# A change to a kernel

A Trainium2 kernel in raw Bass. Each change is traced through the code before it is run; then its result is given, and at the end why.

## The inputs

From the reference program:

~~~python
D_MODEL = 2048
BATCH = 1
SEQ = 256
DEPTH = 1
MIX_WIDTH = D_MODEL
HGRN_HEADS = 8
HGRN_KDIM = 128
HGRN_VDIM = MIX_WIDTH // 2 // HGRN_HEADS
HGRN_CHUNK = 64
ATTN_HEADS = 8
ATTN_HEAD_DIM = MIX_WIDTH // 2 // ATTN_HEADS
IDX_HEADS = 16
IDX_DIM = 64
DSA_TOPK = 256
DSA_QBLOCK = 64
N_MEM = 256
CROSS_HEADS = 4
CROSS_HEAD_DIM = 128
CROSS_WIDTH = CROSS_HEADS * CROSS_HEAD_DIM
D_FF = 4 * D_MODEL
EPS = 1e-6
HG_K = HGRN_HEADS * HGRN_KDIM
HG_V = HGRN_HEADS * HGRN_VDIM
ATT_W = ATTN_HEADS * ATTN_HEAD_DIM
SPLIT_SIZES = (HG_K, HG_K, HG_V, HG_V, ATT_W, ATT_W, ATT_W, IDX_HEADS * IDX_DIM, IDX_DIM, IDX_HEADS)
SPLIT_POINTS = tuple(int(p) for p in np.cumsum(SPLIT_SIZES)[:-1])
IN_WIDTH = int(sum(SPLIT_SIZES))
OUT_WIDTH = HG_V + ATT_W
DEPTH_2 = 2
MEM_LEN = 256
HEAD_DIM = 128
MIX_W = D_MODEL
MEM_HEADS = 4
MEM_W = MEM_HEADS * HEAD_DIM
POOL_W = MIX_W - MEM_W
POOL_WINDOWS = (2, 4, 8, 16)
POOL_GROUPS = len(POOL_WINDOWS)
POOL_GC = POOL_W // POOL_GROUPS
def setup_inputs(seed=0):
    out = dict(first_inputs(seed))
    for name, value in second_inputs(seed + 1).items():
        if name != "x":
            out[name + "_2"] = value
    return out
def setup_inputs(seed=0):
    import zlib
    import numpy as np
    out = dict(_drawn_inputs(seed))
    spreads = {}
    factors = {'hgrn_lb_logits': 8.0,
     'hgrn_onorm': 5.572,
     'attn_qnorm': 8.0,
     'attn_knorm': 8.0,
     'norm_cross': 8.0,
     'mem_norm': 8.0,
     'xq_norm': 8.0,
     'xk_norm': 8.0,
     'norm_mlp': 3.155,
     'norm_g_2': 2.871,
     'mem_norm_g_2': 8.0,
     'a_pool_scale_2': 4.517,
     'kv_norm_g_2': 8.0,
     'cmp_pe_2': 6.907}
    for name, (base, spread) in spreads.items():
        noise = np.random.default_rng([zlib.crc32(name.encode()), seed]).standard_normal(out[name].shape)
        drawn = base * np.exp(spread * noise) if base else spread * noise
        out[name] = __import__('jax').numpy.asarray(drawn.astype(out[name].dtype))
    for name, factor in factors.items():
        out[name] = (out[name] * factor).astype(out[name].dtype)
    return out
~~~

## The kernel

This version passes the check below. Parts that the changes do not touch are left out, as marked.

~~~python
from contextlib import ExitStack
import concourse.bass as bass
from concourse import mybir
F32 = mybir.dt.float32
I32 = mybir.dt.int32
F32R = mybir.dt.float32r
ALU = mybir.AluOpType
ACT = mybir.ActivationFunctionType
AX = mybir.AxisListType.X
P = 128
D = 2048
KT = D // P
T = 256
TH = T // P
# ... lines 15 to 18 left out
RING = 4
CHUNK = 2048
UNITS = 4
# ... lines 22 to 27 left out
N_CMP = (T - CMP_LEN) // CMP_STRIDE + 1
# ... lines 29 to 35 left out
def spread(ap, dim, count):
    shape = list(ap.shape)
    shape[dim] = count
    return ap.broadcast_to(shape)
class Gemm:
    def __init__(self, b0, blocks, g0, groups, rows, width):
        self.b0, self.blocks, self.g0, self.groups, self.rows, self.width = b0, blocks, g0, groups, rows, width
        self.units = 8 * blocks // groups
    def made(self, n=0):
        return 8 * self.b0 + self.units * (n + 1)
# ... lines 46 to 65 left out
def build_program(nc, a):
    PLAN = plan_stream()
    ctx = ExitStack()
    with ctx:
        def sb(name, shape, dt=F32):
            return ctx.enter_context(nc.sbuf_tensor(name, shape, dt))
        def sem(name):
            return ctx.enter_context(nc.semaphore(name))
# ... lines 74 to 77 left out
        hT = sb("hT", [P, KT, T])
        x_high = sb("x_high", [P, KT, T], F32R)
        x_low = sb("x_low", [P, KT, T], F32R)
        ring = sb("ring", [P, RING, CHUNK])
        w_high = sb("w_high", [P, UNITS, CHUNK // 2], F32R)
        w_low = sb("w_low", [P, UNITS, CHUNK // 2], F32R)
        scratch = sb("scratch", [P, 6144])
        heads_scratch = sb("heads_scratch", [P, 3072])
        ident = sb("ident", [P, P])
# ... lines 87 to 104 left out
        bank = [ctx.enter_context(nc.psum_tensor(f"bank{i}", [P, 512], F32)) for i in range(8)]
        landed = [sem(f"landed{i}") for i in range(RING)]
        units_used = sem("units_used")
        high_ready = sem("high_ready")
        low_ready = sem("low_ready")
        evacuated = sem("evacuated")
        mix_gain_in = sem("mix_gain_in")
        gains_in = sem("gains_in")
# ... lines 113 to 118 stand in the diff
        pool_order = sem("pool_order")
        dve_order = sem("dve_order")
        act_order = sem("act_order")
        gains_turned = sem("gains_turned")
        gains_ready = sem("gains_ready")
# ... lines 124 to 199 left out
        G_MIX, G_CROSS, G_MEM, G_MLP, G_2A, G_2B, G_M2A, G_M2B = (slice(16 * i, 16 * i + 16) for i in range(8))
        G_KV, G_FINAL = slice(0, 16), slice(16, 32)
        G_POOL, G_LB = slice(32, 44), slice(44, 60)
# ... lines 203 to 211 left out
        tokens = scratch[:, 0:TH * D].rearrange("p (h n) -> p h n", h=TH)
        final_gain = hT[:, 0:8, :].rearrange("p a t -> p (a t)")
        final_last = hT[:, 8:12, :].rearrange("p a t -> p (a t)").rearrange("p (h n) -> p h n", h=TH)
        final_spare = hT[:, 12:14, :].rearrange("p a t -> p (a t)")
# ... lines 216 to 279 left out
        for h in range(12):
            kv = h // 3
            for branch in range(3):
# ... lines 283 to 287 left out
                elif branch == 1:
# ... lines 289 to 300 left out
        operands, x_made = [("mix", 4), ("cross_mem", 4), ("mem0", 4), ("mix_y", 4), ("cross", 4),
# ... lines 302 to 317 left out
        FIRST_COLS = 512
        FIRST_LOW = 2
        LEAD = 6
        LAG = 3
        TURN_UNITS = 2
# ... lines 323 to 329 stand in the diff
        HID = ("cmp_hid_k", "cmp_hid_v")
        UNBROKEN = ("down0", "down1", "down2")
        NSA_Y = ((24, 36), (28, 40), (32, 44), (48, 52))
        H_TURN_AFTER = (11, 13, 14, 16, 18, 20, 21, 22)
        IDX_SQUARE_STEP, IDX_ROOT_STEP = 10, 14
# ... lines 335 to 355 left out
        def _(sp):
            x_rows = a["x"].rearrange("a (h p) n -> p (a h) n", p=P)
            mem_rows = a["mem"].rearrange("a (h p) n -> p (a h) n", p=P)
            mem2_rows = a["mem_2"].rearrange("a (h p) n -> p (a h) n", p=P)
            sp.dma_start(tokens[:, :, 0:FIRST_COLS], x_rows[:, :, 0:FIRST_COLS]).then_inc(tokens_in, 16)
            def load_other_gains():
                row = 0
                for name, n, view in (("kv_norm_g_2", 16, "(r c) -> r c"), ("final_g_2", 16, "(r c) -> r c"),
# ... lines 364 to 367 left out
                    sp.dma_start(gain_rows[row:row + n, 1, :], rows).then_inc(gains_rest_in, 16)
                    row += n
                sp.dma_start(gain_rows[0:64, 2, :], a["cmp_pe_2"].rearrange("i l d -> (i l) d")).then_inc(gains_rest_in, 16)
            def stream(name, source):
                g = PLAN[name]
                def block_of(n, b, more):
                    for j in range(4):
                        need = 8 * b + 2 * j - 2 * RING + 2
# ... lines 376 to 385 stand in the diff
                peel = g.blocks if g.blocks < 3 or name == "out0" else int(g.b0 == 0)
                for n in range(peel):
                    block_of(n, g.b0 + n, 0)
                if peel < g.blocks:
                    with sp.Fori(0, g.blocks - peel) as i:
                        block_of(i + peel, g.b0 + peel, i * 8)
# ... lines 392 to 401 left out
            def load_memory():
                sp.wait_ge(hg_done, 4)
                sp.dma_start(tokens, mem_rows).then_inc(tokens_in, 16)
# ... lines 405 to 408 left out
            def load_second_memory():
                sp.wait_ge(rows_turned, 16)
                sp.dma_start(tokens, mem2_rows).then_inc(tokens_in, 16)
            stream("cross_v", columns(a["wv_x"].rearrange("l k n -> (l k) n"), 0))
            stream("mem_k0", columns(w_mem[0:D, :], 0))
            stream("mem_v0", columns(w_mem[0:D, :], 512))
            stream("mix_out", columns(a["w_out"].rearrange("l k n -> (l k) n"), 0))
            stream("cross_q", columns(a["wq_x"].rearrange("l k n -> (l k) n"), 0))
            stream("mem_k1", columns(w_mem[D:2 * D, :], 0))
            stream("mem_v1", columns(w_mem[D:2 * D, :], 512))
# ... lines 419 to 425 left out
            sp.wait_ge(norm_sums, 3)
            sp.dma_start(pos_i[:, :], a["positions_2"]).then_inc(misc_in, 16)
            sp.dma_start(cmp_w2[:, :, :, :], a["cmp_w2_2"].rearrange("i (k p) d -> p i k d", p=P)).then_inc(misc_in, 16)
# ... lines 429 to 435 left out
            out0_part = columns(w_out2[0:D, :], 0)
# ... lines 437 to 453 left out
            sp.wait_ge(h_turned, 8)
            sp.wait_ge(x_ready, x_made["nsa"] + 4)
            sp.dma_start(final_gain, spread(a["final_g_2"].rearrange("(o n) -> o n", o=1), 0, P)).then_inc(final_gain_in, 16)
            stream("out1", columns(w_out2[D:2 * D, :], 0))
            out_rows = a["out"].rearrange("a (h p) n -> p (a h) n", p=P)
            for piece, h in ((0, 0), (0, 1), (1, 0)):
                cols = slice(1024 * piece, 1024 * piece + 1024)
                sp.wait_ge(final_rows[h], piece + 1)
                sp.dma_start(out_rows[:, h, cols], tokens[:, h, cols]).then_inc(out_stored, 16)
            sp.wait_ge(out_stored, 64)
        @block.gpsimd
        def _(pool):
            count = [0]
            def then(ins):
                count[0] += 1
                ins.then_inc(pool_order, 1)
                pool.wait_ge(pool_order, count[0])
# ... lines 471 to 473 left out
            then(pool.memset(ident[:, :], 0.0))
            select(ident[:, :], [[-1, P]], 0, 1, ALU.not_equal, 1.0)
# ... lines 476 to 497 left out
            def low_parts(name):
                g = PLAN[name]
                pieces = 4 if name in BESIDE_CHAINS else 2
                def block_of(b, more, more_blocks=False):
                    for u in range(8):
                        r0, rows = g.unit(u)
                        n = rows * g.width // pieces
                        if name in HID and u % 2:
                            pool.wait_ge(hid_low, 4 * HID.index(name) + u // 2 + 1)
                            pool.wait_ge(low_ready, 8 * b + u)
                            pool.sem_inc(low_ready, 1)
                            continue
                        if 8 * b + u < FIRST_LOW and g.b0 == 0 and not more_blocks:
                            pool.wait_ge(low_ready, u + 1)
                            continue
                        if name not in UNBROKEN and 8 * b + u > 0:
                            pool.wait_ge(low_ready, 8 * b + u + more)
                        pool.wait_ge(high_ready, 8 * b + u + 1 + more)
                        for k in range(pieces):
                            part = slice(k * n, k * n + n)
                            first = r0 * g.width + k * n
                            last = pool.tensor_tensor(w_low[:, u % UNITS, part], ring[:, u // 2, first:first + n],
                                                      w_high[:, u % UNITS, part], ALU.subtract)
                        last.then_inc(low_ready, 1)
                peel = g.blocks if g.blocks < 3 else int(g.b0 == 0)
                for n in range(peel):
                    block_of(g.b0 + n, 0)
                if peel < g.blocks:
                    with pool.Fori(0, g.blocks - peel) as i:
                        block_of(g.b0 + peel, i * 8, True)
# ... lines 528 to 530 left out
        def _(pe):
# ... lines 532 to 534 left out
            def parts(u, g):
                rows = g.unit(u)[1]
                return (w[:, u % UNITS, 0:rows * g.width].rearrange("p (k n) -> p k n", k=rows)
                        for w in (w_high, w_low))
# ... lines 539 to 545 left out
            def features_unit(g, b, u, pair, x, first, of, more=0):
                pe.wait_ge(low_ready, 8 * b + u + 1 + more)
                wh, wl = parts(u, g)
                r0, rows = g.unit(u)
                for k in range(rows):
                    kt = first + r0 + k
                    for f in range(g.width // P):
                        cols = slice(f * P, f * P + P)
                        mm = accumulate(pair[f // 2][:, (f % 2) * T:(f % 2) * T + T],
                                        (wh[:, k, cols], wl[:, k, cols]), x(kt),
                                        start=(kt == 0 and f % 2 == 0), stop=(kt == of - 1))
                mm.then_inc(units_used, 1)
            def tokens_unit(g, b, u, pair, x, first, of, more=0):
                pe.wait_ge(low_ready, 8 * b + u + 1 + more)
                wh, wl = parts(u, g)
                r0, rows = g.unit(u)
                for k in range(rows):
                    kt = first + r0 + k
                    xh, xl = x(kt)
                    for h in range(TH):
                        t = slice(h * P, h * P + P)
# ... lines 567 to 569 left out
            def narrow_unit(g, b, u, pair, x, first, of):
                pe.wait_ge(low_ready, 8 * b + u + 1)
# ... lines 572 to 580 left out
            def product(name, unit, x, made=None, ready=x_ready, sums=None, begun=0, sums_at=7):
                g = PLAN[name]
                def block_of(n, more, more_groups, wait):
                    group_free(g.g0 + n, more_groups)
                    for u in range(8):
# ... lines 586 to 589 left out
                        unit(g, g.b0 + n, u, pair_of(g.g0 + n), x, 4 * (u // 2), KT, more)
                peel = g.blocks if g.blocks < 4 else (begun if made is None else 2)
                for n in range(begun, peel):
                    block_of(n, 0, 0, made is not None and n == 0)
                if peel < g.blocks:
                    with pe.Fori(0, (g.blocks - peel) // 2) as i:
                        for q in range(2):
# ... lines 597 to 603 stand in the diff
                pe.wait_ge(gains_in, 5 * 16)
                pe.wait_ge(gains_rest_in, 10 * 16)
                pe.wait_ge(gains_ready, 1)
                pe.transpose(bank[4][:, 0:P], gain_rows[:, 0, :], ident[:, :])
                pe.transpose(bank[4][:, P:P + 65], gain_rows[0:65, 1, :], ident[0:65, 0:65])
                pe.transpose(bank[4][:, 2 * P:2 * P + 64], gain_rows[0:64, 2, :], ident[0:64, 0:64])\
                  .then_inc(gains_turned, 1)
            turned = [0]
            def turn_row(n):
                m = turned[0]
                if m >= 3:
                    pe.wait_ge(rows_kept, m - 2)
                for c in range(2):
                    for h in range(TH):
                        mm = pe.transpose(bank[5 + m % 3][:, c * T + h * P:c * T + h * P + P],
# ... lines 619 to 627 stand in the diff
                mm = pe.matmul(bank[4][:, 0:T], ones[:, :], squares[:, 0:T], start=True, stop=True, skip_group_check=True)
                for h in range(TH if columns else 0):
                    mm = pe.matmul(bank[4][:, T + 2 * h:T + 2 * h + 2], squares[:, h * P:h * P + P], ones[:, 0:2],
                                   start=False, stop=True, skip_group_check=True)
                mm.then_inc(norm_sums, 1)
# ... lines 633 to 639 left out
            def scores(n):
# ... lines 641 to 643 left out
                elif n >= 2:
# ... lines 645 to 652 left out
            def turn_probs(n):
# ... lines 654 to 657 left out
                for h in range(TH):
                    for s in range(TH):
                        w = min(P, (N_CMP if it.widths == CMP else it.widths[h]) - s * P)
                        if w > 0:
                            c = turned_col(s, h)
                            mm = pe.transpose(bank[6][0:w, c:c + P], probs[:, n % DEEP, h, s * P:s * P + w],
                                              ident[:, :])
# ... lines 665 to 684 left out
            def one_unit(name, k):
# ... lines 686 to 693 left out
                unit(g, g.b0 + n, u, pair_of(g.g0 + n), operand, 4 * (u // 2), KT)
# ... lines 695 to 713 left out
                        pe.wait_ge(evacuated, PLAN["nsa_qm"].g0 + 1)
                    attend_step(which, which[0] + n)
                for name, k in trail:
                    one_unit(name, k)
            g = PLAN["hgrn_qf"]
# ... lines 719 to 732 stand in the diff
                pe.wait_ge(hg_dve, 4)
                qs, fs = hg_tiles(hg)
                for t in range(4):
                    mm = pe.matmul(bank[4 + hg][:, t * P:t * P + P], fs[:, t * P:t * P + P], qs[:, t * P:t * P + P],
                                   start=True, stop=True)
# ... lines 738 to 752 left out
            for n in range(2):
                group_free(g.g0 + n)
                for u in range(8):
                    tokens_unit(g, g.b0 + n, u, pair_of(g.g0 + n), operand, 4 * (u // 2), KT)
# ... lines 757 to 759 left out
            with pe.Fori(0, 4) as i:
                for q in range(2):
                    group_free(g.g0 + q, i * 2)
                    for u in range(8):
                        features_unit(g, g.b0 + q, u, pair_of(g.g0 + q), operand, 4 * (u // 2), KT, i * 16)
# ... lines 765 to 768 left out
            for u in range(8):
                narrow_unit(g, g.b0, u, pair_of(g.g0), operand, 4 * (u // 2), KT)
# ... lines 771 to 789 left out
            def index_logits(n):
# ... lines 791 to 794 left out
                elif n:
                    pe.wait_ge(idx_relu, n - 1)
                b = bank[idx_bank(n)]
                r = slice(64 * (n % 2), 64 * (n % 2) + 64)
# ... lines 799 to 803 left out
            for n, beside in enumerate(side_by_side(BESIDE_INDEX, HGRN_OUT_STEPS + IDX_STEPS)):
# ... lines 805 to 810 left out
                if n == 5:
                    pe.wait_ge(evacuated, PLAN["idx_tail"].g0 + 1)
                    for h in range(TH):
                        mm = pe.transpose(bank[4][:, 16 * h:16 * h + 16], idx_w_rows[:, h * P:h * P + P],
                                          ident[64:80, 64:80])
# ... lines 816 to 846 left out
            for u in range(8):
# ... lines 848 to 851 left out
                features_unit(g, g.b0, u, pair_of(g.g0), operand, 4 * (u // 2), KT)
# ... lines 853 to 859 left out
            for u in range(8):
                if u % 2 == 0:
                    group_free(g.g0 + u // 2)
                features_unit(g, g.b0, u, pair_of(g.g0 + u // 2), lambda kt: operand(CROSS_Y + kt), 0, 4)
            def add_down_rows(j, pair):
                for f in range(4):
                    for h in range(TH):
                        col = (f % 2) * T + h * P
                        pe.matmul(pair[f // 2][:, col:col + P], down_rows[:, h, (4 * j + f) * P:(4 * j + f) * P + P],
                                  ident[:, :], start=False, stop=False, skip_group_check=True)
            def turn_up(n):
                pe.wait_ge(hidden_squared, 2 * n + 1)
                pe.wait_ge(hidden_ready, n + 1)
                for f in range(4):
                    for h in range(TH):
                        col = (f % 2) * T + h * P
                        mm = pe.transpose(bank[5 + f // 2][:, col:col + P], up_rows[:, h, f * P:f * P + P], ident[:, :])
                mm.then_inc(hidden_turned, 1)
            def turn_down(j):
# ... lines 879 to 881 left out
                for f in range(4):
                    for h in range(TH):
                        col = (f % 2) * T + h * P
                        mm = pe.transpose(bank[5 + f // 2][:, col:col + P],
                                          down_rows[:, h, (4 * j + f) * P:(4 * j + f) * P + P], ident[:, :])
                mm.then_inc(down_turned, 1)
            for part in range(4):
                g = PLAN[f"up{part}"]
                for n in range(4):
                    group_free(g.g0 + n)
                    for u in range(8):
# ... lines 893 to 896 left out
                        tokens_unit(g, g.b0 + n, u, pair_of(g.g0 + n), operand, 4 * (u // 2), KT)
# ... lines 898 to 900 left out
                for n in range(4):
                    group_free(g.g0 + n)
                    last = part == 3 and n == 3
                    for u in range(8):
# ... lines 905 to 908 left out
                        (features_unit if last else tokens_unit)(g, g.b0 + n, u, pair_of(g.g0 + n), hidden_tile,
# ... lines 910 to 920 left out
            for u in range(8):
# ... lines 922 to 925 left out
                features_unit(g, g.b0, u, pair_of(g.g0 + j),
# ... lines 927 to 937 left out
            for c, name in enumerate(HID):
# ... lines 939 to 942 left out
                for u in range(8):
                    pe.wait_ge(low_ready, 8 * g.b0 + u + 1)
                    wh, wl = parts(u, g)
                    for k in range(4):
                        l = 4 * u + k
                        cols = slice(4 * N_CMP * l, 4 * N_CMP * l + P)
                        xh, xl = (zpe(c, part)[:, cols] for part in range(2))
# ... lines 950 to 952 left out
            def turn_hidden():
                pe.wait_ge(hid_act, 2)
                pe.wait_ge(rope_angle, 1)
                for c in range(2):
                    for m in range(2):
                        n = 64 * (2 * c + m)
                        mm = pe.transpose(bank[6][:, n:n + 4 * N_CMP], hid_rows[:, c, m * P:m * P + P],
                                          ident[0:4 * N_CMP, 0:4 * N_CMP])
# ... lines 961 to 971 left out
            def turn_gates():
                pe.wait_ge(evacuated, PLAN["nsa_gate"].g0 + 1)
                pe.wait_ge(norm_root, 5)
                for h in range(TH):
                    mm = pe.transpose(bank[4][:, 36 * h:36 * h + 36], gate_rows[:, h * P:h * P + P], ident[0:36, 0:36])
                mm.then_inc(gates_turned, 1)
            def turn_h(i):
# ... lines 979 to 982 left out
                for k in range(4):
                    mm = pe.transpose(bank[4][:, k * P:k * P + P], hT[:, 4 * (i // 2) + k, (i % 2) * P:(i % 2) * P + P],
                                      ident[:, :])
# ... lines 986 to 997 left out
        def _(act):
            count = [0]
            def then(ins):
                count[0] += 1
                ins.then_inc(act_order, 1)
                act.wait_ge(act_order, count[0])
            made = [0]
            gemm_of = {b: g for g in PLAN.values() for b in range(g.b0, g.b0 + g.blocks)}
            last_unit = 8 * len(gemm_of)
# ... lines 1007 to 1013 stand in the diff
                act.activation(w_high[:, u % UNITS, 0:n], ring[:, u // 2, r0 * g.width:r0 * g.width + n], ACT.Copy)\
                   .then_inc(high_ready, 1)
            def high(count):
                for k in range(made[0], min(made[0] + count, last_unit)):
                    high_unit(gemm_of[k // 8], k // 8, k % 8)
                made[0] += count
            def high_parts(name, root=None, but_last=False, sums_at=7, begun=0):
# ... lines 1021 to 1030 left out
                if turns >= 2:
                    with act.Fori(0, turns) as i:
                        for u in range(first, first + 8):
                            high_unit(g, g.b0 + u // 8, u % 8, i * 8)
# ... lines 1035 to 1043 left out
            def flat_h(t):
                return hT[:, t:t + 4, :].rearrange("p a t -> p (a t)")
            def square(c, squares):
                act.activation(squares[:, c * 1024:c * 1024 + 1024], flat_h(4 * c), ACT.Square).then_inc(norm_squares, 1)
            def h_high_parts(slot, cols, t0, n):
                for t in range(t0, t0 + n):
                    last = act.activation(x_high[:, t, :], hT[:, t, :], ACT.Copy,
                                          scale=gains[:, slot, cols.start + t:cols.start + t + 1])
                last.then_inc(h_high, 1)
            def norm_turn(name, slot, cols, squares=scratch, freed=0, begun=0):
                g = PLAN[name]
                high_parts(name, but_last=True, begun=begun)
                for u in range(8):
# ... lines 1057 to 1059 left out
                    elif u == 0:
                        act.wait_ge(evacuated, g.g0 + 3)
                    if 0 <= u - freed < 6:
                        h_high_parts(slot, cols, 2 * (u - freed), 2)
# ... lines 1064 to 1068 left out
                h_high_parts(slot, cols, 12, 4)
            def root(columns=False):
                n = T + 2 * TH if columns else T
                act.wait_ge(norm_sums, normed[0] + 1)
                inverse_root(scale_all[:, 0:n], bank[4][:, 0:n], D).then_inc(norm_root, 1)
                normed[0] += 1
            def first_rows_root():
                act.wait_ge(rows_squared, 1)
                act.activation(tok_rstd[:, 2:4], tok_rstd[:, 0:2], ACT.Sqrt, scale=1.0 / D, bias=eps_col[:, 0:1])\
# ... lines 1078 to 1091 left out
            def heads(pairs, units, rows=None, late=None):
                for first, steps in batches(pairs, units):
# ... lines 1094 to 1104 left out
                    if rows == first:
                        act.wait_ge(rows_squared, 3)
                        then(act.activation(tok_rstd[:, 2:4], tok_rstd[:, 0:2], ACT.Ln, scale=1.0 / D,
# ... lines 1108 to 1122 left out
            def rows_high_parts(cols, lead=LEAD_FROM, late=()):
                for n in range(KT // 2):
# ... lines 1125 to 1128 left out
                    for c in range(2):
                        t = 2 * n + c
                        last = act.activation(x_high[:, t, :], bank[5 + m % 3][:, c * T:c * T + T], ACT.Copy,
                                              scale=gains[:, 0, cols.start + t:cols.start + t + 1])
# ... lines 1133 to 1147 left out
            def keep_turned(n):
# ... lines 1149 to 1153 left out
                c = slice(P, 3 * P) if it.widths == CMP else (slice(P, 4 * P) if it.widths == CAUSAL else slice(0, 4 * P))
# ... lines 1155 to 1177 left out
            rows_high_parts(G_MIX, FIRST_LEAD_FROM)
# ... lines 1179 to 1199 left out
            high(20 - made[0] + 8 * PLAN["hgrn_v"].b0)
# ... lines 1201 to 1279 left out
            def high_pooled(n):
                act.wait_ge(units_used, 8 * (PLAN["pool_in"].b0 + 5) + (3 * n + 2) // 2 + 1)
# ... lines 1282 to 1298 left out
            for c in range(2):
                for part in range(2):
                    act.activation(zpe(c, part)[:, n_blocks:n_blocks + P - 4 * N_CMP], ident[:, 0:P - 4 * N_CMP], ACT.Copy)
# ... lines 1302 to 1334 left out
            for i, n in enumerate(H_TURN_AFTER):
# ... lines 1336 to 1338 left out
                act.activation(tokens[:, i % 2, (i // 2) * 512:(i // 2) * 512 + 512], bank[4][:, :], ACT.Copy)\
# ... lines 1340 to 1343 left out
            def high_y(c):
                act.wait_ge(y_gated, c + 1)
                act.wait_ge(units_used, 8 * PLAN["nsa_zm"].b0 + 2 * c + 2)
# ... lines 1347 to 1357 left out
            for j in range(4):
# ... lines 1359 to 1364 left out
                for h in range(TH):
# ... lines 1366 to 1369 left out
                    act.activation(final_spare, tokens[:, h, 512 * j:512 * j + 512], ACT.Square,
                                   accum_out=final_sums[:, h, j:j + 1]).then_inc(final_squares, 1)
            act.wait_ge(final_summed, 1)
            act.activation(final_dev, final_mean, ACT.Sqrt, scale=1.0 / D, bias=eps_col[:, 0:1]).then_inc(final_sqrt, 1)
            act.wait_ge(final_root, 1)
            act.activation(tokens[:, 1, 0:1024], tokens[:, 1, 0:1024], ACT.Copy, scale=final_scale[:, 1:2])\
               .then_inc(final_rows[1], 1)
            act.activation(tokens[:, 1, 1024:1536], tokens[:, 1, 1024:1536], ACT.Copy, scale=final_scale[:, 1:2])
            act.activation(tokens[:, 1, 1536:D], final_last[:, 1, :], ACT.Copy, scale=final_scale[:, 1:2])\
               .then_inc(final_rows[1], 1)
            act.wait_ge(final_rows[1], 2)
            act.dma_start(a["out"].rearrange("a (h p) n -> p (a h) n", p=P)[:, 1, 1024:D], tokens[:, 1, 1024:D])\
               .then_inc(out_stored, 16)
        @block.vector
        def _(dve):
            count = [0]
            def then(ins):
                count[0] += 1
                ins.then_inc(dve_order, 1)
                dve.wait_ge(dve_order, count[0])
# ... lines 1390 to 1395 left out
            def keep(name, dst):
                g = PLAN[name]
                if g.groups < 4:
                    for n in range(g.groups):
                        read_out(g, n, 0, dst)
                else:
                    with dve.Fori(0, g.groups // 2) as i:
                        for q in range(2):
                            read_out(g, q, i, dst)
# ... lines 1405 to 1433 left out
            def residual_group(name, j):
                g = PLAN[name]
                dve.wait_ge(units_used, g.made(j))
                for c in range(2):
                    h = hT[:, 4 * j + 2 * c:4 * j + 2 * c + 2, :].rearrange("p a t -> p (a t)")
                    last = dve.tensor_tensor(h, bank[2 * ((g.g0 + j) % 2) + c][:, :], h, ALU.add)
                last.then_inc(evacuated, 1)
            def residual(name):
                g = PLAN[name]
                dve.wait_ge(evacuated, g.g0)
                with dve.Fori(0, 2) as i:
                    for q in range(2):
                        n = g.g0 + q
                        dve.wait_ge(units_used, i * (2 * g.units) + g.made(q))
                        for c in range(2):
                            h = hT[:, bass.ds(i * 8 + (4 * q + 2 * c), 2), :].rearrange("p a t -> p (a t)")
                            last = dve.tensor_tensor(h, bank[2 * (n % 2) + c][:, :], h, ALU.add)
                        last.then_inc(evacuated, 1)
            def flat(x, t, n):
                return x[:, t:t + n, :].rearrange("p a t -> p (a t)")
            def split(src, high, low):
                then(dve.tensor_copy(high, src))
                return dve.tensor_tensor(low, src, high, ALU.subtract)
            def split_tile_group(t, c, n):
                split(pair_tile(t, n), flat(x_high, n * c, n), flat(x_low, n * c, n)).then_inc(x_ready, 1)
            normed = [0]
            highs = [0]
            def h_low_parts(slot, cols, t0, n):
                highs[0] += 1
                dve.wait_ge(h_high, highs[0])
                for t in range(t0, t0 + n):
                    last = dve.scalar_tensor_tensor(out=x_low[:, t, :], in0=hT[:, t, :],
                                                    scalar=gains[:, slot, cols.start + t:cols.start + t + 1],
                                                    in1=x_high[:, t, :], op0=ALU.mult, op1=ALU.subtract)
# ... lines 1468 to 1482 left out
            def residual_and_operand(name, slot, cols, squares=scratch, begun=0):
# ... lines 1484 to 1487 left out
                for p in range(6):
                    last = h_low_parts(slot, cols, 2 * p, 2)
# ... lines 1490 to 1493 left out
                h_low_parts(slot, cols, 12, 4).then_inc(x_ready, 1)
# ... lines 1495 to 1497 left out
            def scale_rows(n):
# ... lines 1499 to 1501 left out
                for h in range(TH):
                    last = dve.tensor_scalar(tokens[:, h, :], tokens[:, h, :], tok_rstd[:, 4 + h:5 + h], None, ALU.mult)
                last.then_inc(rows_scaled, 1)
            def square_rows(n):
                dve.wait_ge(tokens_in, 16 * (n + 2))
                for h in range(TH):
                    last = dve.tensor_tensor_reduce(pair_tile(48 + 8 * h, 8), tokens[:, h, :], tokens[:, h, :], 1.0, 0.0,
# ... lines 1509 to 1525 stand in the diff
                        dve.wait_ge(rows_kept, turned[0])
                        dve.sem_inc(x_ready, 1)
                    for work in after.get(n, ()):
                        work()
# ... lines 1530 to 1598 left out
            def other_gains():
# ... lines 1600 to 1603 left out
                for col in (G_KN, G_XK):
                    dve.tensor_scalar(gains[:, 1, col:col + 1], bank[4][:, P + col:P + col + 1], -ATT_SCALE, None, ALU.mult)
                dve.tensor_copy(pe_cols[:, :, :].rearrange("p i l -> p (i l)"), bank[4][:, 2 * P:2 * P + 64])\
                   .then_inc(gains_ready, 1)
                dve.wait_ge(gains_ready, 2)
# ... lines 1609 to 1622 stand in the diff
            then(dve.tensor_scalar(lower[:, 8:16], lower[:, 0:8], -1.0, 1.0, ALU.mult, ALU.add))
            dve.memset(hg_diag, 0.0).then_inc(hg_placed, 1)
            scale_known()
            keep("hgrn_qf", scaled_tiles(0))
            dve.wait_ge(evacuated, PLAN["hgrn_v"].g0)
# ... lines 1628 to 1650 left out
            def place_diagonal(hg):
                dve.wait_ge(hg_placed, 1 + hg)
                dve.wait_ge(hg_scores, 1 + hg)
                dve.copy_predicated(diag_of(hg), spread(ident[:, :].rearrange("p (m t) -> p m t", m=1), 1, 4).bitcast(I32),
# ... lines 1655 to 1671 left out
            for step in range(HG_STEPS):
# ... lines 1673 to 1677 left out
                if s < len(LEVELS):
# ... lines 1679 to 1682 left out
                    if w < CHUNK_T:
                        dve.tensor_tensor(dec[:, :, 1, :], cum[:, :, 1, :], mid, ALU.subtract)
                    else:
                        dve.tensor_copy(dec[:, :, 1, :], cum[:, :, 1, :])
                    dve.tensor_tensor(dec[:, :, 0, :], mid, cum[:, :, 0, :], ALU.subtract).then_inc(hg_exp, 1)
                else:
# ... lines 1689 to 1693 left out
                    dve.tensor_tensor(dec[:, :, 1, :], total(1), cum[:, :, 1, :], ALU.subtract)
                    then(dve.tensor_tensor(dec[:, :, 0, :], total(0), cum[:, :, 0, :], ALU.subtract))
# ... lines 1696 to 1737 left out
            both = [(0, slice(0, P), P), (1, slice(P, P + T), T)]
# ... lines 1739 to 1765 left out
            def mask_works(h, w):
                acc, bias = idx_score[:, h, 0:w], sel_bias[:, h, 0:w]
                def start():
                    then(dve.tensor_tensor(acc, acc, causal_at[h][:, 0:w], ALU.subtract))
# ... lines 1770 to 1776 left out
            early, late = (mask_works(h, w) for h, _, w in both)
            operand_rows("cross_mem", G_MEM, after={3 + n: early[2 * n:2 * n + 2] for n in range(5)})
# ... lines 1779 to 1781 left out
            operand_rows("mem0", G_M2A, after={4 + n: (lambda n=n: normed_head(MIX_PAIRS[BATCH + n]),) for n in range(BATCH)})
            places = {"mem_k0": keys(48), "mem_v0": rows(mem_v0)}
            attend(DSA, BESIDE_DSA[LEAD:-TRAIL], places)
            for c in range(4):
                if c == 2:
                    read_out_ended(BESIDE_DSA[-TRAIL:], places)
                dve.wait_ge(units_used, 8 * PLAN["mem_v0"].b0 + 2 * c + 2)
# ... lines 1789 to 1791 left out
            operand_rows("mem1", G_M2B, after={1: (lambda: keep("cross_q", scaled_tiles(16)),)})
# ... lines 1793 to 1795 left out
            dve.wait_ge(units_used, 8 * PLAN["mem_v1"].b0 + CROSS_Y // 2 + 2)
            split(pair_tile(28, 4), flat(x_high, CROSS_Y, 4), flat(x_low, CROSS_Y, 4)).then_inc(x_ready, 1)
# ... lines 1798 to 1812 left out
            for part in range(4):
                g = PLAN[f"up{part}"]
                for q in range(4):
# ... lines 1816 to 1832 left out
                    for c in range(2):
                        last = dve.tensor_tensor(low[:, c * 512:c * 512 + 512], bank[5 + c][:, :],
                                                 high[:, c * 512:c * 512 + 512], ALU.subtract)
# ... lines 1836 to 1838 left out
                elif part < 3:
# ... lines 1840 to 1842 left out
            for j in range(3):
                read_out(PLAN["down3"], j, 0, added_rows(down_rows))
                dve.wait_ge(down_turned, j + 1)
                for c in range(2):
                    h = hT[:, 4 * j + 2 * c:4 * j + 2 * c + 2, :].rearrange("p a t -> p (a t)")
# ... lines 1848 to 1861 left out
            def window(n):
                u = proj[:, 3 * n:3 * n + 3, :]
                src = u
                for s in range(n + 1):
                    d = 1 << s
                    dst = ping[s % 2]
                    dve.tensor_copy(dst[:, :, 0:d], src[:, :, 0:d])
                    then(dve.tensor_tensor(dst[:, :, d:T], src[:, :, d:T], src[:, :, 0:T - d], ALU.add))
                    src = dst
                rc = spread(proj[:, 44 + n:45 + n, :], 1, 3)
                then(dve.tensor_tensor(src, src, rc, ALU.mult))
                then(dve.tensor_tensor(proj[:, 32 + 3 * n:35 + 3 * n, :], src, u, ALU.subtract))
# ... lines 1874 to 1886 left out
            def low_split(t, x, n):
                splits[0] += 1
                dve.wait_ge(split_high, splits[0])
                dve.tensor_tensor(flat(x_low, x, n), pair_tile(t, n), flat(x_high, x, n), ALU.subtract).then_inc(x_ready, 1)
# ... lines 1891 to 1928 left out
            def rope_angles():
# ... lines 1930 to 1935 left out
                then(dve.tensor_scalar(turns, turns, 12582912.0, None, ALU.subtract))
# ... lines 1937 to 1941 left out
            def build_blocks(c):
# ... lines 1943 to 1945 left out
                for kv in range(4):
                    z = proj[:, 4 * c + kv, :].rearrange("p (m r) -> p r m", r=CMP_STRIDE)
                    for half in range(2):
                        l = slice(CMP_STRIDE * half, CMP_STRIDE * half + CMP_STRIDE)
# ... lines 1950 to 1954 left out
            def low_blocks(c):
                dve.wait_ge(blocks_high, c + 1)
                high, low = (zpe(c, part)[:, 0:n_blocks].rearrange("p (l n) -> p l n", l=CMP_LEN) for part in range(2))
                dve.tensor_tensor(low, blocks, high, ALU.subtract).then_inc(x_ready, 1)
            def hidden_low(c, u):
                b = 8 * PLAN[HID[c]].b0 + u
                dve.wait_ge(high_ready, b + 1)
                dve.tensor_tensor(w_low[:, u % UNITS, :], ring[:, u // 2, CHUNK // 2:CHUNK], w_high[:, u % UNITS, :],
                                  ALU.subtract).then_inc(hid_low, 1)
# ... lines 1964 to 2022 left out
            def low_y(c):
                dve.wait_ge(y_high, c + 1)
                dve.tensor_tensor(flat(x_low, 4 * c, 4), pair_tile(NSA_Y[c][0], 4), flat(x_high, 4 * c, 4), ALU.subtract)\
# ... lines 2026 to 2040 left out
            for j in range(4):
                g, cols = PLAN["out1"], slice(512 * j, 512 * j + 512)
                if j < 3:
                    read_out(g, j, 0,
                             lambda n, c, b: dve.tensor_tensor(tokens[:, c, cols], b[:, :], tokens[:, c, cols], ALU.add))
                    dve.wait_ge(evacuated, g.g0 + j + 1)
                else:
                    dve.wait_ge(units_used, g.made(j))
                    for h in range(TH):
                        dve.tensor_tensor(tokens[:, h, cols], pair_rows(g.g0 + j)[h][:, :], tokens[:, h, cols], ALU.add)\
# ... lines 2051 to 2054 left out
                for h in range(TH):
                    dst = tokens[:, h, cols] if j < 3 else final_last[:, h, :]
                    last = dve.tensor_tensor(dst, tokens[:, h, cols], final_gain[:, cols], ALU.mult)
# ... lines 2058 to 2088 left out
~~~

## The check

Each version is built for the chip and then run in the instruction-level simulator with its race detector on. The run must end, and the outputs must be finite and agree with the reference within bounds. A version can fail by a data race, a semaphore race, a deadlock, NaN or inf, wrong values, a read of memory that it has not written, or a refusal by the build. The simulator fills memory that was never written with NaN and refuses most reads of bytes that still belong to an earlier tile.

## Change 1, to the kernel above

~~~diff
--- before.py
+++ after.py
@@ -113,6 +113,8 @@
         gains_rest_in = sem("gains_rest_in")
         tokens_in = sem("tokens_in")
         tokens_rest_in = sem("tokens_rest_in")
+        tokens_last_in = sem("tokens_last_in")
+        first_in = sem("first_in")
         misc_in = sem("misc_in")
         out_stored = sem("out_stored")
         consts_ready = sem("consts_ready")
@@ -323,7 +325,7 @@
         TRAIL = 2
         LEAD_FROM = (0, 0, 0, 1, 2, 3, 4, 5, 6)
         EARLY_LEAD_FROM = tuple(range(9))
-        FIRST_LEAD_FROM = (0, 1, 4, 5, 6, 7, 8, 9, 10)
+        FIRST_LEAD_FROM = (0, 1, 2, 3, 4, 6, 8, 9, 10)
         MLP_SUMS_AT = 9
         TURN_AT = 2
         ROPED = 2
@@ -376,10 +378,17 @@
                         if need > 0:
                             sp.wait_ge(low_ready, need + more)
                         dst = ring[:, j, 0:g.rows * g.width].rearrange("p (k n) -> p k n", k=g.rows)
-                        sp.dma_start(dst, source(n, j)).then_inc(landed[j], 16)
-                        if g.b0 == 0 and isinstance(n, int) and n == 0 and j == 0:
-                            sp.dma_start(tokens[:, :, FIRST_COLS:D], x_rows[:, :, FIRST_COLS:D]).then_inc(tokens_rest_in, 16)
-                        if g.b0 == 0 and isinstance(n, int) and n == 0 and j == 1:
+                        first = g.b0 == 0 and isinstance(n, int) and n == 0
+                        if first and j == 0:
+                            sp.dma_start(dst[:, 0:2, :], source(n, j)[:, 0:2, :]).then_inc(first_in, 16)
+                            sp.dma_start(dst[:, 2:4, :], source(n, j)[:, 2:4, :]).then_inc(landed[j], 16)
+                        else:
+                            sp.dma_start(dst, source(n, j)).then_inc(landed[j], 16)
+                        if first and j < 2:
+                            cols = slice(FIRST_COLS * (1 + j), FIRST_COLS * (2, 4)[j])
+                            sp.dma_start(tokens[:, :, cols], x_rows[:, :, cols])\
+                              .then_inc((tokens_rest_in, tokens_last_in)[j], 16)
+                        if first and j == 2:
                             load_other_gains()
                         if name == "cross_v" and j == 1:
                             load_second_memory()
@@ -597,7 +606,11 @@
                             block_of(peel + q, i * 16, i * 2, False)
             operand = lambda kt: (x_high[:, kt, :], x_low[:, kt, :])
             hidden_tile = lambda kt: (hidden[:, 0, kt, :], hidden[:, 1, kt, :])
+            def keep_warm(count):
+                for _ in range(count):
+                    pe.matmul(bank[3][:, 0:P], ident[:, :], ident[:, :], start=True, stop=True)
             pe.wait_ge(consts_ready, 1)
+            keep_warm(6)
             pe.wait_ge(mix_gain_in, 16)
             pe.transpose(bank[4][:, 0:16], gain_rows[0:16, 0, :], ident[0:16, 0:16]).then_inc(gains_turned, 1)
             def turn_other_gains():
@@ -619,9 +632,11 @@
                                           tokens[:, h, (2 * n + c) * P:(2 * n + c) * P + P], ident[:, :])
                 mm.then_inc(rows_turned, 1)
                 turned[0] += 1
+            keep_warm(4)
             pe.wait_ge(tokens_in, 16)
             for n in range(2):
                 turn_row(n)
+            keep_warm(10)
             normed = [0]
             def norm_sum(squares=scratch, columns=False):
                 pe.wait_ge(norm_folded, normed[0] + 1)
@@ -719,14 +734,15 @@
             for n in range(4):
                 group_free(g.g0 + n)
                 for u in range(8):
-                    if n == 0:
+                    if n == 0 and u:
                         pe.wait_ge(rows_kept, u + 1)
                     if n == 1 and u == 4:
                         norm_sum(pair_tile(16, 16), columns=True)
                     features_unit(g, g.b0 + n, u, pair_of(g.g0 + n), operand, 4 * (u // 2), KT)
-                    if n == 0 and u == 0:
+                    if n == 0 and u == 4:
                         turn_other_gains()
-                        pe.wait_ge(tokens_rest_in, 16)
+                    if n == 0 and u in (0, 2):
+                        pe.wait_ge(tokens_last_in if u else tokens_rest_in, 16)
                     if n == 0 and u < 6:
                         turn_row(u + 2)
             def hgrn_diagonal(hg):
@@ -1007,7 +1023,11 @@
             def high_unit(g, b, u, more=0):
                 r0, rows = g.unit(u)
                 n = rows * g.width
-                if u % 2 == 0:
+                if b == 0 and u == 0:
+                    act.wait_ge(first_in, 16)
+                if b == 0 and u == 1:
+                    act.wait_ge(landed[0], 16)
+                elif u % 2 == 0 and (b or u):
                     act.wait_ge(landed[u // 2], 16 * (b + 1) + 2 * more)
                 if 8 * b + u >= UNITS:
                     act.wait_ge(units_used, 8 * b + u + 1 - UNITS + more)
@@ -1509,17 +1529,24 @@
                                                     ALU.mult, ALU.add, tok_rstd[:, h:h + 1])
                 last.then_inc(rows_squared, 1)
             turned = [0]
+            def first_low(u):
+                dve.wait_ge(high_ready, u + 1)
+                dve.tensor_tensor(w_low[:, u, :], ring[:, 0, 1024 * u:1024 * u + 1024], w_high[:, u, :], ALU.subtract)\
+                   .then_inc(low_ready, 1)
             def operand_rows(name, cols, keep_h=False, after={}):
                 for n in range(KT // 2):
                     m = turned[0]
                     srcs = [(2 * n + c, bank[5 + m % 3][:, c * T:c * T + T],
                              gains[:, 0, cols.start + 2 * n + c:cols.start + 2 * n + c + 1]) for c in range(2)]
                     dve.wait_ge(rows_high, m + 1)
-                    if keep_h:
+                    if keep_h and n:
                         dve.tensor_copy(flat(hT, 2 * n, 2), bank[5 + m % 3][:, :])
                     for t, src, gain in srcs:
                         last = dve.scalar_tensor_tensor(out=x_low[:, t, :], in0=src, scalar=gain, in1=x_high[:, t, :],
                                                         op0=ALU.mult, op1=ALU.subtract)
+                    if keep_h and n == 0:
+                        first_low(0)
+                        last = dve.tensor_copy(flat(hT, 0, 2), bank[5 + m % 3][:, :])
                     last.then_inc(rows_kept, 1)
                     turned[0] += 1
                     if n % 2:
@@ -1609,14 +1636,10 @@
                 lb0 = gains[:, 1, G_LB.start:G_LB.start + 8]
                 lb1 = gains[:, 1, G_LB.start + 8:G_LB.start + 16]
                 dve.tensor_tensor(lower[:, 8:16], lb0, lb1, ALU.subtract).then_inc(hg_dve, 1)
-            def first_low(u):
-                dve.wait_ge(high_ready, u + 1)
-                dve.tensor_tensor(w_low[:, u, :], ring[:, 0, 1024 * u:1024 * u + 1024], w_high[:, u, :], ALU.subtract)\
-                   .then_inc(low_ready, 1)
             dve.wait_ge(gains_turned, 1)
             dve.tensor_copy(gains[:, 0, G_MIX], bank[4][:, G_MIX]).then_inc(gains_ready, 1)
             dve.wait_ge(gains_ready, 1)
-            operand_rows("mix", G_MIX, keep_h=True, after={0: (lambda: first_low(0),), 1: (lambda: first_low(1),), 2: (other_gains,)})
+            operand_rows("mix", G_MIX, keep_h=True, after={1: (lambda: first_low(1),), 5: (other_gains,)})
             fold(pair_tile(16, 16))
             dve.wait_ge(hg_act, 1)
             dve.wait_ge(consts_ready, 3)
~~~

### Trace

1. Hunks in order.
 - Two semaphores, `tokens_last_in` and `first_in`.
 - `FIRST_LEAD_FROM` becomes (0,1,2,3,4,6,8,9,10).
 - SP: ring slot 0's first load is split in two, the rest of `tokens` is loaded in two pieces, and `load_other_gains` moves from j = 1 to j = 2.
 - PE: `keep_warm` writes `bank[3][:, 0:P]` from `ident`, 6 + 4 + 10 times.
 - PE: unit 0 no longer waits on `rows_kept`, `turn_other_gains` moves from after unit 0 to after unit 4, and token waits follow units 0 and 2.
 - ACT: `high_unit` waits differ for block 0, units 0 and 1.
 - DVE: in trip 0 of `operand_rows`, `first_low(0)` comes before the `hT` copy; `other_gains` moves from trip 2 to trip 5.

2. Split load. PE's unit 0 handles kt 0 and 1, and `first_low` takes 1024 floats per unit, so a unit is two rows of 512 and slot 0 holds four. The first DMA fills ring 0:1024 under `first_in`; the second fills 1024:2048 under `landed[0]`. Each semaphore has one DMA in flight here, so 16 means landed, as the Trainium skill's DMA page requires.
 - ACT unit 0 waits `first_in` 16 and reads 0:1024.
 - Its second `if` is false, and the `elif` is false because `(b or u)` is 0.
 - Unit 1 waits `landed[0]` 16 and reads 1024:2048.
 - Unit 2 takes the `elif` and waits `landed[1]` 16.
 - Block 1, unit 0 waits `landed[0]` 32. Slot 0 still earned only 16 in block 0, so the count matches.

3. Could `first` be true inside the SP loop? There `n` is `i + peel`, not an `int`, and `g.b0 == 0` gives peel 1. Only trip 0 splits. Slot 0 is refilled at b = 1, j = 0, with need = 8 - 8 + 2 = 2, so both halves have been consumed by the low parts, each of which waited on its high part. That closes reuse. The body of `source` is left out; if its result matches `dst`'s p, k, n shape, slicing k at 0:2 and 2:4 is consistent.

4. Token pieces. j = 0 gives columns 512:1024; j = 1 gives 512·2 : 512·4 = 1024:2048. With the first 0:512 all 2048 columns are covered without overlap. PE `turn_row(n)` reads 256 columns from 256n.
 - Rows 0 and 1 read 0:512 after `tokens_in`.
 - After unit 0, PE waits `tokens_rest_in` and row 2 reads 512:768; row 3 reads 768:1024.
 - After unit 2, PE waits `tokens_last_in` and row 4 reads 1024:1280. Row 7, after unit 5, ends at 2048.

 SP issues both pieces before any positive `need`, so neither wait can close a cycle.

5. `keep_warm`. Is `ident` written? `consts_ready` 1 precedes it and already guards the transposes that use `ident`. Operands are [128,128] fp32 in SBUF and the output is 128 fp32 columns in one bank, which is legal. Does it disturb an accumulation? Group 0 uses banks 0 and 1; bank 3 first serves group 1, after all the warm-up products. Group 1's first matmul there has kt = 0, f = 2, so `start` is true. The Trainium skill's PSUM page says that clears the bank's bits over the written quadrants and overwrites, and its TensorE page says matmuls complete in program order. DVE reads bank 3 only behind `units_used`. The stale identity sums cannot reach a result.

6. Unit 0 without `rows_kept`: what proves `x_low[:, 0:2]` is written? In trip 0 DVE waits `rows_high` 1, issues the two `scalar_tensor_tensor` writes, then in `first_low(0)` waits `high_ready` 1 and increments `low_ready` on the subtraction. PE `features_unit` waits `low_ready` 1. The increment sits on a DVE instruction queued after both writes, and the Trainium skill describes VectorE as strict FIFO with the next operation held until the pipe drains, so completion of the third covers the two before it. `x_high` 0 and 1 is covered by DVE's own `rows_high` wait.
 Could another engine supply the first `low_ready`? Pool's first two units only wait on `low_ready` u + 1; SP does not increment it. Only DVE can raise it to 1 and 2.

7. Bank 5 in trip 0: the `hT` copy now comes last. `last` is rebound to that copy, so `rows_kept` 1 follows both the `x_low` reads and the copy. PE overwrites bank 5 in `turn_row(3)`, m = 3, after `rows_kept` 1. For n ≥ 1 the copy still precedes the last `scalar_tensor_tensor`, which carries the increment. No read is left outside the handshake.

8. Does the new DVE stop deadlock? DVE trip 0 waits `high_ready` 1. The ACT lines that consume the lead table are left out. If the table counts units made before step n, unit 0 falls between ACT steps 0 and 1; if it is differenced after a step, the same place results. ACT needs `rows_turned` 2 at most by then, and PE did `turn_row` 0 and 1 beforehand. Unit 0 needs only `first_in`. Trip 1's `first_low(1)` needs unit 1, due by entry 2; ACT step 2 at worst asks for `turn_row(2)`, which PE issues after unit 0.

9. Middle trips. Entry 5 is 6, so units 4 and 5 are made around step 4 or 5 and need `units_used` 1 and 2; `turn_row(4)` already follows PE unit 2. Entry 6 is 8: units 6 and 7 need 3 and 4; `turn_row(5)` follows unit 3, the fourth. Entries 7 and 8 make units 8 and 9, needing 5 and 6; `turn_row(6)` and `(7)` follow units 4 and 5. Under either placement no wait points forward.

10. `other_gains` after trip 5. Trip 5 needs `rows_high` 6, hence `turn_row(5)`, after unit 3. DVE then awaits the second `gains_turned`, which PE gives after unit 4. Unit 4 needs `rows_kept` 5 (trip 4) and `low_ready` 5, from Pool behind ACT's unit 4. Neither needs DVE past trip 5. Unit 5 needs `rows_kept` 6, incremented before `other_gains`. `turn_row(6)` asks only `rows_kept` 4. ACT's unseen waits on other gains are not printed, but `rows_high_parts` reads `G_MIX`, ready since `gains_ready` 1.
 Bank 4: PE's overwrite waits `gains_ready` 1, after the `G_MIX` copy; the next write is `norm_sum` in group 1, behind `norm_folded`, whose fold follows `operand_rows` on DVE. `load_other_gains` at j = 2 is still issued before the stream's first positive `need`; PE awaits all 160 of `gains_rest_in`.

11. `first_low` is now defined before `operand_rows`, and both uses are after its definition. Its operands are unchanged. Two extra semaphores are small, though the total is not printed.

12. Forecast: pass. The riskiest new access is PE unit 0's read of `x_low` without `rows_kept`; it is closed by `first_low`'s `.then_inc(low_ready, 1)` behind both writes on DVE's queue. The remaining doubt lies in the omitted ACT lead lines.

Verdict before the run: it passes the check (chance of passing: 88 in 100).

### Result

The version passed the check. It also gave the right result on a Trainium2 chip.

## Why change 1 passed

A near version failed with a semaphore race:

~~~text
SemaphoreRace: PE (I-3255) waits for semaphore $112 tokens_rest_in >= 16, which can be met by SP (I-57) (incremented it to 16) and also by SP (I-59) (incremented it to 32): on hardware the wait may pass after either.
~~~

From that version to this one:

~~~diff
--- before.py
+++ after.py
@@ -114,4 +114,5 @@
         tokens_in = sem("tokens_in")
         tokens_rest_in = sem("tokens_rest_in")
+        tokens_last_in = sem("tokens_last_in")
         first_in = sem("first_in")
         misc_in = sem("misc_in")
@@ -386,5 +387,6 @@
                         if first and j < 2:
                             cols = slice(FIRST_COLS * (1 + j), FIRST_COLS * (2, 4)[j])
-                            sp.dma_start(tokens[:, :, cols], x_rows[:, :, cols]).then_inc(tokens_rest_in, 16)
+                            sp.dma_start(tokens[:, :, cols], x_rows[:, :, cols])\
+                              .then_inc((tokens_rest_in, tokens_last_in)[j], 16)
                         if first and j == 2:
                             load_other_gains()
@@ -741,5 +743,5 @@
                         turn_other_gains()
                     if n == 0 and u in (0, 2):
-                        pe.wait_ge(tokens_rest_in, 16 + 8 * u)
+                        pe.wait_ge(tokens_last_in if u else tokens_rest_in, 16)
                     if n == 0 and u < 6:
                         turn_row(u + 2)
~~~

The place that breaks most easily is the split load of the remaining token columns. SP issues the j = 0 and j = 1 pieces with no positive `need` between them, so both can be in flight. The version gives each its own semaphore, `.then_inc((tokens_rest_in, tokens_last_in)[j], 16)`, and PE waits `tokens_last_in if u else tokens_rest_in` at 16: the first piece before `turn_row(2)`, the second before `turn_row(4)`.

The near version put both pieces on `tokens_rest_in` and waited `16 + 8 * u`, which is 16 after unit 0 and 32 after unit 2. Its message names the first wait: `tokens_rest_in >= 16` can be met by I-57 (to 16) and by I-59 (to 32). The three differing places are exactly the new semaphore, the increment and the wait.

The rule is in the message and in the Trainium skill's DMA page. Each participating engine posts its own +1, so early completions of the second DMA can fill the count to 16 before the first has fully landed. One semaphore per in-flight DMA prevents that. The wait for 32 was not ambiguous in the same way, since it needs both increments in full. The near version on a chip: not run.

The trace in hindsight. Step 4 covers the deciding place: it pairs each column range with its own wait, but does not say why a shared semaphore would fail. Only step 2 uses that rule, for the ring halves. Step 12 ranks the `x_low` read as riskiest instead.

Step 6 is false in "with the next operation held until the pipe drains": the skill's VectorE page says a next operation that is not held starts earlier, and that DRAIN is no data-visibility fence.

Steps 8 and 9 rested on left-out ACT lead lines, and step 5 on the unprinted `read_out`. The pass settles for the simulated run that no deadlock arises there; the chip gave the right result as reported.

To carry over. When one DMA is split into pieces that are in flight together and a consumer waits for the first alone, check that each piece increments its own semaphore rather than successive counts of one.
